# A change to a kernel

A Trainium2 kernel in raw Bass. Each change is traced through the code before it is run; then its result is given, and at the end why.

## The inputs

From the reference program:

~~~python
D_MODEL = 2048
BATCH = 1
SEQ = 256
DEPTH = 1
HG_HEADS = 16
HG_KDIM = 128
HG_VDIM = 128
HG_WIDTH = HG_HEADS * HG_KDIM
HG_CHUNK = 64
ATTN_GROUPS = ((128, 1), (512, 4), (2048, 16))
ATTN_HEADS_PER_GROUP = 4
HEAD_DIM = 128
ATTN_WIDTH = len(ATTN_GROUPS) * ATTN_HEADS_PER_GROUP * HEAD_DIM
ATTN_OUT = ATTN_HEADS_PER_GROUP * HEAD_DIM
ROPE_THETA = 10000.0
D_FF = 5632
CONV_WIDTH = 3
NORM_EPS = 1e-6
NEG_INF = -1e30
IN_COLS = 4 * HG_WIDTH + 3 * ATTN_WIDTH + 2 * D_MODEL
MIX_WIDTH = D_MODEL
LRU_WIDTH = MIX_WIDTH // 2
GMLP_WIDTH = MIX_WIDTH - LRU_WIDTH
IN_WIDTH = 2 * LRU_WIDTH + 2 * GMLP_WIDTH
LRU_HEADS = 8
LRU_HEAD_DIM = LRU_WIDTH // LRU_HEADS
CONV_WIDTH_2 = 4
CONV_LEFT = 2
LRU_C = 8.0
GMLP_HEADS = 8
GMLP_HEAD_DIM = GMLP_WIDTH // GMLP_HEADS
CHUNK = 128
PEER_HEADS = 8
PEER_KEYS = 128
PEER_EXPERTS = PEER_KEYS * PEER_KEYS
PEER_TOPK = 16
PEER_QDIM = 256
PEER_HALF = PEER_QDIM // 2
PEER_BLOCK = 128
EPS = 1e-6
_drawn_inputs = setup_inputs
def setup_inputs(seed=0):
    out = dict(first_inputs(seed))
    for name, value in second_inputs(seed + 1).items():
        if name != "x":
            out[name + "_2"] = value
    return out
def setup_inputs(seed=0):
    import zlib
    import numpy as np
    out = dict(_drawn_inputs(seed))
    spreads = {}
    factors = {'hg_norm_g': 3.499,
     'conv_b': 2.867,
     'lru_b_a_2': 33.788,
     'lru_b_x_2': 20.991,
     'gmlp_ln_g_2': 13.557,
     'gmlp_ln_b_2': 14.663,
     'final_norm_g_2': 7.974,
     'norm2_g': 2.683,
     'ffn_norm_g_2': 3.425}
    for name, (base, spread) in spreads.items():
        noise = np.random.default_rng([zlib.crc32(name.encode()), seed]).standard_normal(out[name].shape)
        drawn = base * np.exp(spread * noise) if base else spread * noise
        out[name] = __import__('jax').numpy.asarray(drawn.astype(out[name].dtype))
    for name, factor in factors.items():
        out[name] = (out[name] * factor).astype(out[name].dtype)
    return out
~~~

## The kernel

This version passes the check below. Parts that the changes do not touch are left out, as marked.

~~~python
import math
from contextlib import ExitStack
import numpy as np
import concourse.bass as bass
from concourse import mybir
F32 = mybir.dt.float32
F32R = mybir.dt.float32r
U32 = mybir.dt.uint32
ALU = mybir.AluOpType
ACT = mybir.ActivationFunctionType
AX = mybir.AxisListType.X
ADD, SUB, MUL = ALU.add, ALU.subtract, ALU.mult
P = 128
T = 256
D = 2048
# ... lines 16 to 43 left out
def shape_constants():
# ... lines 45 to 49 left out
    half = 64
    inv = np.exp(np.float32(-math.log(10000.0)) * np.arange(half, dtype=np.float32) * np.float32(2.0 / 128))
# ... lines 52 to 70 left out
class Once:
    def __init__(self, engine):
        self.engine, self.met = engine, {}
    def wait_ge(self, sem, value):
        if self.met.get(id(sem), 0) < value:
            self.met[id(sem)] = value
            self.engine.wait_ge(sem, value)
# ... lines 78 to 85 left out
    def up(self):
        self.n += 1
        return 1
# ... lines 89 to 92 left out
        before = self.n
# ... lines 94 to 96 left out
class Block:
    def __init__(self, role, weight, c0, kt, src, n=512, tall=False):
        self.role, self.weight, self.c0, self.kt, self.src = role, weight, c0, kt, src
        self.tall, self.n = tall, 256 if tall else n
        self.both = role[0] in ("q", "f", "up", "xr", "gr")
        self.whole = role[0] == "wq"
        self.kc = 8 if tall else 4
        self.half = self.kc // 2 * self.n
# ... lines 105 to 151 left out
class Plan:
    def __init__(self):
# ... lines 154 to 157 left out
        for i, b in enumerate(self.blocks):
            self.at[b.role] = i
            b.first = len(self.subs)
            for k0 in self.k_order(b):
                self.chunks.append((b, k0))
                for half in range(2):
                    self.subs.append((b, k0 + half * (b.kc // 2), len(self.chunks) - 1, half))
# ... lines 165 to 203 left out
        return None if any(b.free is None for b in banks) else max([t] + [b.free for b in banks])
# ... lines 205 to 244 left out
    def convert_upto(self, end):
        while self.next_conv < min(end, self.split_subs):
            s = self.next_conv
            b, _, c, half = self.subs[s]
            if half == 0:
                free = self.lo[2 * (c - NR) + 1] if c >= NR else 0.0
                self.landed[c] = max(self.put("DMA", 2.6, free), free + 5.4)
            hi = self.put("ACT", 0.12 + b.half / 1090, max(self.landed[c], self.taken[s - NS] if s >= NS else 0.0), "convert", s)
            self.lo[s] = self.put("DVE", 0.16 + b.half / 960, hi + 0.1)
# ... lines 254 to 364 left out
        for i, bank in enumerate((self.T0, self.T1)):
# ... lines 366 to 502 left out
    def scan_pair(self, p):
# ... lines 504 to 519 left out
        for hd in (2 * p, 2 * p + 1):
# ... lines 521 to 530 left out
            at["X"] = self.M0.take(1)
# ... lines 532 to 560 left out
    def gates(self, k):
# ... lines 562 to 577 left out
        for i in range(3):
            yield "DVE", lambda: t
            t2 = self.put("DVE", 1.2, t, "lru_square", k, i)
            if i == 1:
                root = t2
        yield "ACT", lambda: root
        t = self.put("ACT", 2.4, root, "lru_root", k)
# ... lines 585 to 625 left out
        bank = (self.M0, self.M1)[h % 2]
# ... lines 627 to 663 left out
        bank = (self.M0, self.M1)[t]
# ... lines 665 to 669 left out
        bank.free = self.done(("sc0", t), self.put("ACT", 0.45, x, "first_keep", t))
# ... lines 671 to 673 left out
    def choose(self, t, h, after=None):
# ... lines 675 to 790 left out
    def lay(self):
# ... lines 792 to 794 left out
        self.add("scale")
# ... lines 796 to 863 left out
            self.resume(self.tasks[0], self.clock["DVE"])
def strided(a, *dims):
    return bass.AP(tensor=a.tensor, offset=a.offset, ap=[list(a.ap[0])] + [list(d) for d in dims])
def program(nc, io, out):
    plan = Plan()
    blocks, subs, chunks = plan.blocks, plan.subs, plan.chunks
    with ExitStack() as ctx:
        def sem(name):
            return ctx.enter_context(nc.semaphore(name))
        top = [16512]
        def at(name, shape, offset, dt=F32):
            return nc.alloc_sbuf_tensor_at(name, [P] + list(shape), dt, offset=offset)
        def low(name, shape, dt=F32):
            t = at(name, shape, top[0], dt)
            top[0] += (int(np.prod(shape)) * 4 + 31) // 32 * 32
            return t
        class Area:
            def __init__(self, start, end):
                self.o, self.end = start, end
            def get(self, name, shape, dt=F32):
                t = at(name, shape, self.o, dt)
                self.o += (int(np.prod(shape)) * 4 + 31) // 32 * 32
                assert self.o <= self.end, (name, self.o, self.end)
                return t
        ident = low("ident", [128])
        cst1 = low("cst1", [65])
        cst2 = low("cst2", [128])
        cw = low("cw", [4, 88])
        iota = low("iota", [16])
        hbufs = [top[0]]
        keep = low("keep", [2, T])
        eps = low("eps", [1])
        lb = low("lb", [16])
        oml = low("oml", [16])
        st6 = low("st6", [2, 4, 6])
        mv = low("mv", [2, 2])
        ms = low("ms", [2])
        sq = low("sq", [2])
# ... lines 902 to 907 stand in the diff
        psp = low("psp", [16])
        hbufs.append(top[0])
        diag = low("diag", [4, 128])
        hb = [at(f"hb{i}", [2, T], o) for i, o in enumerate(hbufs)]
        qs = at("qs", [2, T], hbufs[1])
        xo = top[0]
        X = low("X", [2, D])
        u0 = top[0]
        u = low("u", [2, 16, T], F32R)
        raw0 = top[0]
        raw = low("raw", [NR, 2048])
        wh = low("wh", [NS, 1024], F32R)
        wl = low("wl", [NS, 1024], F32R)
        Z = top[0]
        END = 229344
        u5 = at("u5", [16, T], END - 16384)
        uh, ul = u[:, 0, :, :], u[:, 1, :, :]
        area = Area(Z, END)
        xs = area.get("xs", [2, D])
        E = at("E", [8, 2 * T], xo)
        area = Area(Z, END)
        obh = area.get("obh", [4, T], F32R)
        obl = area.get("obl", [4, T], F32R)
        mo = area.o
        qb = area.get("qb", [4, T])
        kb = area.get("kb", [4, T])
        Gb = area.get("Gb", [4, T])
        vb, gb = [None, None], [None, None]
        vb[1] = area.get("vb1", [2, 512])
        so = area.o
        vb[0] = area.get("vb0", [2, 512])
        gb[0] = area.get("gb0", [2, 512])
        scan_o = area.o
        gb[1] = area.get("gb1", [2, 512])
        hmask = area.get("hmask", [8, P])
        ATb = [area.get(f"AT{i}", [3, P]) for i in range(2)]
        on = area.get("o_n", [2, P])
        junk = area.get("junk", [P])
# ... lines 946 to 1015 left out
        pi = area.get("pi", [2, 16], U32)
        pf = area.get("pf", [2, 16])
        sel = area.get("sel", [2, 16])
        sg8 = area.get("sg8", [1])
        ids = [area.get(f"ids{i}", [128], U32) for i in range(2)]
        gw = [area.get(f"gw{i}", [8, 16]) for i in range(2)]
        dots = [area.get(f"dots{i}", [128]) for i in range(2)]
        qTt = area.get("qTt", [4, T])
        squares = area.get("squares", [512])
        fsum = area.get("fsum", [2, 5])
        kyN = at("kyN", [16, P], Z + 16384)
        Ub += [area.get("Ub1", [D]), at("Ub2", [D], u0), at("Ub3", [D], u0 + 16384)]
        halves_at = [raw0 + 8192 * (NR + i) for i in range(4)]
        place = [u0 + 8192, u0 + 24576, u0, u0 + 16384, Z + 8192]
        place += [raw0 + 8192 * ((plan.split_subs // 2 + i) % NR) for i in range(NR)]
        place += [Z + 24576, halves_at[0], halves_at[2], halves_at[1], halves_at[3]]
        place += [place[i] for i in AGAIN]
        Wb = [at(f"Wb{i}", [2048], place[i]) for i in range(16)]
        first_v = at("first_Vb", [D], place[V_PLACES[0]])
        Vb = [vb0] + [at(f"Vb{i}", [D], place[V_PLACES[i]]) for i in range(1, 10)]
        area = Area(END - 16384, END)
        Vb += [area.get(f"Vb{i}", [D]) for i in range(10, NV)]
        banks = {n: ctx.enter_context(nc.psum_tensor(n, [P, 512], F32))
                 for n in ("W0", "W1", "W2", "W3", "T0", "T1", "M0", "M1")}
        T0, T1, M0, M1 = (banks[n] for n in ("T0", "T1", "M0", "M1"))
        pairs = [(banks["W0"], banks["W1"]), (banks["W2"], banks["W3"])]
        s_raw = [sem(f"raw{i}") for i in range(NR)]
        s_whole = [sem(f"whole{i}") for i in range(16)]
        s_hi, s_lo, s_taken = sem("hi"), sem("lo"), sem("taken")
        s_pair = [sem("pair0"), sem("pair1")]
        s_bank = {n: sem(f"free_{n}") for n in ("T0", "T1", "M0", "M1")}
        s_T0, s_T1, s_M0, s_M1 = (s_bank[n] for n in ("T0", "T1", "M0", "M1"))
        s_act, s_dve = sem("act_order"), sem("dve_order")
        s_x, s_xr = [sem("x0"), sem("x1")], [sem("xr0"), sem("xr1")]
        s_ident, s_st1, s_st2, s_cws, s_iota = (sem(f"ld_{n}") for n in ("ident", "st1", "st2", "cw", "iota"))
        s_cos, s_sin, s_am, s_hm = (sem(f"ld_{n}") for n in ("cos", "sin", "amask", "hmask"))
        s_g1, s_lwa, s_lwx, s_ws, s_lng, s_lnb = (sem(f"ld_{n}") for n in ("g1", "lwa", "lwx", "ws", "lng", "lnb"))
        s_g2, s_key, s_gf = (sem(f"ld_{n}") for n in ("g2", "keys", "gf"))
# ... lines 1054 to 1059 stand in the diff
        s_val, s_sqr, s_hms, s_hrs, s_onT = (sem(f"scan_{n}") for n in ("val", "square", "ms", "rs", "oT"))
        s_gsig, s_qsig, s_qg, s_ln, s_conv = (sem(n) for n in ("g_sig", "q_sig", "q_gated", "ln_f", "conv"))
        s_mix = sem("mix")
        s_cv, s_gelu, s_ab, s_gh, s_g = (sem(n) for n in ("conv0", "gelu", "ab", "gh", "g"))
        s_wsm, s_vn, s_gmx = (sem(n) for n in ("wsm", "vn", "sgu_mm"))
        s_lgate, s_ldec, s_lsq, s_lroot, s_lscan = (sem(f"lru_{n}") for n in ("gate", "decay", "square", "root", "scan"))
        s_ggr, s_xc = sem("ggr"), sem("xc")
        s_xg, s_rb, s_rowm, s_scaled, s_x1 = (sem(n) for n in ("x_gained", "rstd_wide", "row_mm", "scaled", "x_scaled"))
        s_hoa, s_hoh, s_ho = sem("ho_gated"), sem("ho_hi"), sem("ho_lo")
        s_xn, s_kym, s_smm, s_bsub, s_bexp, s_ids, s_gw = (
            sem(n) for n in ("xn", "key_mm", "score_mm", "best", "best_exp", "ids", "gw"))
        s_first = sem("first_head")
        s_u, s_v = [sem(f"u{i}") for i in range(NU)], [sem(f"v{i}") for i in range(NV)]
        s_dot, s_dgelu, s_dact, s_diag, s_spread, s_out = (
            sem(n) for n in ("dot", "dot_gelu", "dot_act", "diag", "spread", "stored"))
        s_half, s_ones, s_gain, s_wide = (sem(n) for n in ("half_spread", "ones", "gain_mm", "gain_wide"))
        s_final, s_fsq, s_fms, s_froot, s_frs, s_yd, s_ya = (
            sem(f"final_{n}") for n in ("x", "square", "sum", "root", "rstd", "y_dve", "y_act"))
        con = io["consts"]
        def cslice(n):
            o, w = CONST[n]
            return con[:, o:o + w]
        def source(c):
            b, k0 = chunks[c]
            w = io[b.weight][0]
            if b.n == 384:
                w = w.rearrange("(k p) n -> p k n", p=P)[:, k0:k0 + b.kc, :]
                return [w[:, :, b.c0 + 512 * g:b.c0 + 512 * g + P] for g in range(3)]
            return w[:, b.c0:b.c0 + b.n].rearrange("(k p) n -> p k n", p=P)[:, k0:k0 + b.kc, :]
        x_dram = io["x"][0].rearrange("(t p) d -> p t d", p=P)
        out_d = out[0].rearrange("(t p) d -> p t d", p=P)
        eu, ev = io["peer_u_2"][0], io["peer_v_2"][0]
        turn_from = {0: xs, 1: mix, 2: X, 3: X, 4: uN, 5: X}
        turn_gain = {0: (cst1, 0), 2: (cst1, 16), 3: (cst2, 0), 5: (cst2, 16)}
        scale_of = {0: 0}
        out_banks = [[M0, M1, T0, T1], [banks[n] for n in ("W0", "W1", "W2", "W3")]]
        CK = [slice(512 * j, 512 * (j + 1)) for j in range(4)]
        def col(k):
# ... lines 1098 to 1125 left out
        def sync(e):
            e = Once(e)
            q = e.engine
            for t in range(2):
                q.dma_start(X[:, t, :], x_dram[:, t, :]).then_inc(s_x[t], 16)
# ... lines 1131 to 1134 left out
            for c in range(first_whole):
# ... lines 1136 to 1139 left out
                dst = raw[:, c % NR, 0:2 * b.half].rearrange("p (k n) -> p k n", n=b.n)
# ... lines 1141 to 1170 left out
            for t in range(2):
                for j in (0, 2, 1, 3):
# ... lines 1173 to 1176 left out
                    q.dma_start(out_d[:, t, CK[j]], X[:, t, CK[j]]).then_inc(s_out, 16)
            e.wait_ge(s_out, 128)
        def tensor(q):
# ... lines 1180 to 1237 left out
            def whole(s, b, k0, n, part):
                i = s // 2 - plan.split_subs // 2
                w = Wb[i][:, s % 2 * b.half:(s % 2 + 1) * b.half].rearrange("p (k n) -> p k n", n=b.n)
# ... lines 1241 to 1283 left out
            def sub(s, part):
# ... lines 1285 to 1290 left out
                H = wh[:, s % NS, 0:b.half].rearrange("p (k n) -> p k n", n=b.n)
                L = wl[:, s % NS, 0:b.half].rearrange("p (k n) -> p k n", n=b.n)
# ... lines 1293 to 1368 left out
            def scan_cross(hd):
                e.wait_ge(s_M0, plan.scan[hd]["X"])
                q.matmul(M0[:, 0:P], E[:, 7, half_of(hd, 0)], E[:, 7, half_of(hd, 1)], start=True, stop=True).then_inc(s_cross, 1)
            def scan_values(hd):
# ... lines 1373 to 1376 left out
                e.wait_ge(s_M0, plan.scan[hd]["X"] + 1)
# ... lines 1378 to 1434 left out
            def gain():
                e.wait_ge(s_gf, 16)
                e.wait_ge(s_ones, 1)
                e.wait_ge(*pair_done(("wq", 6)))
                e.wait_ge(*pair_done(("wq", 7)))
                for j in range(4):
                    i = q.matmul(out_banks[1][j][:, :], squares[0:1, 0:P], gf[0:1, CK[j]], start=True, stop=True)
                i.then_inc(s_gain, 1)
            def spread(n):
                t, k = divmod(n, 128)
                if n == 0:
                    for bank in (plan.T0, plan.T1, plan.M0, plan.M1):
                        e.wait_ge(s_bank[bank.name], bank.n)
                if n == 128:
                    e.wait_ge(s_wide, 4)
                r = SPREADS.index(n)
                e.wait_ge(s_diag, r + 1)
                e.wait_ge(s_v[n % NV], 16 * (n // NV + 1))
                for j in (0, 1) if n in HALVES else range(4):
                    i = q.matmul(out_banks[t][j][:, :], diag[:, r % 4, :], v_row(n)[:, CK[j]], start=k == 0,
                                 stop=k == 127 or n == LAST_WHOLE and j > 1)
                    if n == 255 and j == 0:
                        i.then_inc(s_half, 1)
                i.then_inc(s_spread, 1)
            walk({"setup": setup, "turn_vectors": turn_vectors, "turn": turn, "sub": sub, "first": first, "first_scores": first_scores,
                  "rope_turn": rope_turn,
                  "attn_scores": attn_scores, "attn_turn": attn_turn, "attn_values": attn_values,
                  "scan_levels": scan_levels, "scan_cross": scan_cross, "scan_values": scan_values,
                  "scan_turn": scan_turn, "row": row, "turn_ws": turn_ws, "lru_gate": lru_gate, "sgu_mix": sgu_mix,
                  "turn_keys": turn_keys, "key_scores": key_scores, "gain": gain, "spread": spread})
        def scalar(q):
            e = Once(q)
            me = Tally()
            table = [""]
            def logs():
                if table[0] != "logs":
                    q.preload_act_table_set("natural_log_exp_and_others")
                table[0] = "logs"
            def setup():
                q.dma_start(ident[:, :], cslice("ident")).then_inc(s_ident, 16)
# ... lines 1475 to 1480 stand in the diff
                    src = io["gmlp_b_s_2"][0] if src is None else src.rearrange("o (k p) -> (o k) p", p=P)
                    q.dma_start(st2[r0:r0 + src.shape[0], :], src).then_inc(s_st2, 16)
# ... lines 1483 to 1490 stand in the diff
            def feed():
                q.preload_act_table(ACT.Sqrt)
                root(2, ms)
# ... lines 1494 to 1502 stand in the diff
                    return
                name, before = plan.uT[ep, k // 2]
                if ep in (2, 3):
                    e.wait_ge(s_taken, last_of("u0" if ep == 2 else "u2"))
                e.wait_ge(s_uT, turned_at(ep, k))
                if ep not in turn_gain:
                    v = banks[name][:, :].rearrange("p (k t) -> p k t", k=2)
                    q.activation(u1h[k // 4][:, k % 4:k % 4 + 2, :], v, ACT.Copy).then_inc(s_bank[name], 1)
                    return
                gain, g0 = turn_gain[ep]
                e.wait_ge(s_kept, 1 if gain is cst1 else 3)
                if ep == 5:
                    q.activation(u5[:, k, :], banks[name][:, 0:T], ACT.Copy, scale=gain[:, g0 + k:g0 + k + 1]).then_inc(s_bank[name], 1)
                    return
                q.activation(uh[:, k, :], banks[name][:, 0:T], ACT.Copy, scale=gain[:, g0 + k:g0 + k + 1])
                q.activation(uh[:, k + 1, :], banks[name][:, T:2 * T], ACT.Copy,
                             scale=gain[:, g0 + k + 1:g0 + k + 2]).then_inc(s_bank[name], 1)
            def bounds():
                e.wait_ge(s_lbt, 1)
                q.activation(lb[:, :], lbt[:, :], ACT.Sigmoid)
                q.activation(oml[:, :], lbt[:, :], ACT.Sigmoid, scale=-1.0).then_inc(s_lb, 1)
                e.wait_ge(s_sp0, 1)
                q.activation(sa[1][:, :], sa[0][:, :], ACT.Exp).then_inc(s_sp1, 1)
            def convert(s):
                b, _, c, half = subs[s]
                r = raw[:, c % NR, half * b.half:(half + 1) * b.half]
                e.wait_ge(s_raw[c % NR], 16 * plan.parts[c])
                if s >= NS:
                    e.wait_ge(s_taken, s - NS + 1)
                q.activation(wh[:, s % NS, 0:b.half], r, ACT.Copy).then_inc(s_hi, 1)
            def out(n, *half):
                b = blocks[n]
                what, *k = b.role
                pr = pairs[n % 2]
                if not b.both:
                    e.wait_ge(s_taken, b.end)
                if what == "v":
                    if k[0]:
# ... lines 1541 to 1556 left out
                elif what == "gate_b":
                    e.wait_ge(s_T1, plan.ob_done)
                    table[0] = "sigmoid"
                    for i in range(2):
                        q.activation(XB[:, i, CK[k[0]]], pr[i][:, :], ACT.Sigmoid).then_inc(s_pair[n % 2], 1)
# ... lines 1562 to 1569 left out
                elif what == "gv":
                    for i in range(2):
                        e.wait_ge(s_rb, 2)
                        q.activation(vN[:, i, CK[k[0]]], pr[i][:, :], ACT.Gelu_apprx_tanh,
                                     scale=rr[:, i:i + 1]).then_inc(s_pair[n % 2], 1)
                elif what == "gu":
                    for i in range(2):
                        e.wait_ge(s_rb, 2)
                        q.activation(uN[:, i, CK[k[0]]], pr[i][:, :], ACT.Gelu_apprx_tanh,
                                     scale=rr[:, i:i + 1]).then_inc(s_pair[n % 2], 1)
# ... lines 1580 to 1585 left out
            def up_tap(ab, j):
# ... lines 1587 to 1592 left out
                for i in range(2):
                    c = 44 * ab + 2 * j + i
                    q.activation(y[:, i, :], hb[ab][:, i, :], ACT.Identity, scale=cw[:, 2, c:c + 1],
# ... lines 1596 to 1603 left out
            def conv_start(b):
                e.wait_ge(s_scaled, 44 + b + 1)
                for i in range(2):
                    h = 2 * b + i
                    q.activation(xc[:, h, :], hb[b % 2][:, i, :], ACT.Identity, scale=cst2[:, 48 + h:49 + h],
# ... lines 1609 to 1626 left out
            def f_log(p):
# ... lines 1628 to 1630 left out
                q.activation(of_pair(kb, p), of_pair(Gb, p), ACT.Sigmoid, scale=-1.0)
# ... lines 1632 to 1634 left out
                for slot, hd in slots:
                    q.activation(kb[:, slot, :], kb[:, slot, :], ACT.Copy, scale=oml[:, hd:hd + 1])
                logs()
                for slot, hd in slots:
                    i = q.activation(Gb[:, slot, :], Gb[:, slot, :], ACT.Ln, scale=oml[:, hd:hd + 1], bias=lb[:, hd:hd + 1])
                i.then_inc(s_ln, 1)
            def attn_exp(n):
# ... lines 1642 to 1645 left out
                q.activation(S[:, 0:w], S[:, 0:w], ACT.Exp, scale=SCALE, bias=sm[:, n, 1:2],
                             accum_out=sm[:, n, 2:3]).then_inc(s_pexp, 1)
# ... lines 1648 to 1665 left out
            def scan_square(hd):
                e.wait_ge(s_val, hd + 1)
                h2 = hs[:, hd % 2, :, :]
                q.activation(junk[:, :], T0[:, col(1)], ACT.Square, accum_out=h2[:, 0, 0:1]).then_inc(s_act, me.up())
                e.wait_ge(s_act, me.n)
                q.activation(junk[:, :], T0[:, col(2)], ACT.Square, accum_out=h2[:, 1, 0:1]).then_inc(s_sqr, 1)
            def scan_root(hd):
# ... lines 1673 to 1677 left out
                q.activation(h2[:, :, 1], h2[:, :, 1], ACT.Exp, scale=-0.5).then_inc(s_hrs, 1)
            def scan_out(hd):
# ... lines 1680 to 1683 left out
                q.activation(oah[hd // 8][:, hd % 8, :], T1[:, 0:T], ACT.Copy, scale=cst1[:, 64:65]).then_inc(s_T1, 1)
            def second():
                for r in range(4, 8):
                    root(r, ms)
# ... lines 1688 to 1690 left out
            def scale_x():
                e.wait_ge(s_uT, turned_at(3, 14))
                e.wait_ge(s_rb, 2)
                for t in range(2):
                    q.activation(X[:, t, :], X[:, t, :], ACT.Copy, scale=rf[:, t:t + 1]).then_inc(s_x1, 1)
# ... lines 1696 to 1700 left out
            def gmlp_stat():
                for i in range(2):
                    e.wait_ge(s_ms, 8 + i + 1)
                    q.activation(sq[:, i:i + 1], mv[:, i, 1:2], ACT.Sqrt, bias=eps[:, 0:1]).then_inc(s_root, 1)
# ... lines 1705 to 1712 left out
            def lru_decay(k):
# ... lines 1714 to 1717 left out
                for g in range(4):
                    q.activation(A_[:, g, :], R_[:, g, :], ACT.Exp, scale=nsp[:, w0 + g:w0 + g + 1])
                    i = q.activation(H_[:, g, :], R_[:, g, :], ACT.Tanh, scale=psp[:, w0 + g:w0 + g + 1])
                i.then_inc(s_ldec, 1)
            def lru_root(k):
                e.wait_ge(s_lsq, k + 1)
                q.activation(R_[:, :, :], R_[:, :, :], ACT.Sqrt).then_inc(s_lroot, 1)
# ... lines 1725 to 1734 left out
            def peer():
                root(10, ms)
                root(11, ms)
# ... lines 1738 to 1751 left out
            def first_keep(t):
# ... lines 1753 to 1755 left out
                q.activation(sc[:, 0, t, :, :], banks[name][:, 0:T].rearrange("p (h q) -> p h q", h=2),
                             ACT.Copy, scale=rstd[:, t:t + 1]).then_inc(s_bank[name], 1)
            def keep_scores(h):
# ... lines 1759 to 1761 left out
                for t in range(2):
                    i = q.activation(sc[:, h, t, :, :],
                                     banks[name][:, T * t:T * t + T].rearrange("p (h q) -> p h q", h=2),
                                     ACT.Copy, scale=rstd[:, t:t + 1])
                i.then_inc(s_bank[name], 1)
            def top_weights(t, h):
                v = gw[t][:, h, :]
                e.wait_ge(s_bsub, 8 * t + h + 1)
                q.activation(v, v, ACT.Exp, accum_out=sg8[:, 0:1]).then_inc(s_bexp, 1)
# ... lines 1771 to 1775 left out
            def spread(n):
# ... lines 1777 to 1781 left out
                q.activation(diag[:, r % 4, :], ident[:, :], ACT.Copy, scale=dots[t][:, k:k + 1]).then_inc(s_diag, 1)
            def gain():
                e.wait_ge(s_gain, 1)
                for j in range(4):
                    q.activation(gf[:, CK[j]], out_banks[1][j][:, :], ACT.Copy).then_inc(s_wide, 1)
            def finish(t):
                q.preload_act_table(ACT.Sqrt)
                for i, j in enumerate((2, 3, 0, 1) if t else range(4)):
                    e.wait_ge(s_final, 4 * t + i + 1)
                    if t or i:
                        e.wait_ge(s_act, me.n)
                    square = q.activation(squares[:, :], X[:, t, CK[j]], ACT.Square, accum_out=fsum[:, t, j:j + 1])
                    if i < 3:
                        square.then_inc(s_act, me.up())
                square.then_inc(s_fsq, 1)
                e.wait_ge(s_fms, t + 1)
                q.activation(fsum[:, t, 4:5], fsum[:, t, 4:5], ACT.Sqrt, scale=1.0 / D, bias=eps[:, 0:1]).then_inc(s_froot, 1)
                e.wait_ge(s_frs, t + 1)
                for j in (2, 3):
                    q.activation(X[:, t, CK[j]], xn[:, t, CK[j]], ACT.Copy, scale=rstd[:, t:t + 1]).then_inc(s_ya, 1)
            walk({"setup": setup, "scale": scale, "feed": feed, "turn": turn, "bounds": bounds, "convert": convert, "out": out,
                  "up_tap": up_tap, "up_gelu": up_gelu, "up_high": up_high, "conv_start": conv_start, "gr_gelu": gr_gelu, "rope_keep": rope_keep, "q_sigmoid": q_sigmoid, "f_log": f_log, "attn_exp": attn_exp, "attn_turned": attn_turned,
                  "attn_out": attn_out, "scan_exp": scan_exp, "scan_crossed": scan_crossed, "scan_square": scan_square,
                  "scan_root": scan_root, "scan_out": scan_out, "second": second, "row": row, "scale_x": scale_x, "turn_ws": turn_ws,
                  "gmlp_stat": gmlp_stat, "lru_sigmoid": lru_sigmoid, "lru_decay": lru_decay, "lru_root": lru_root,
                  "a_hi": a_hi, "turn_hi": turn_hi, "peer": peer, "turn_keys": turn_keys, "first_out": first_out, "first_keep": first_keep,
                  "keep_scores": keep_scores,
                  "top_weights": top_weights, "weigh": weigh, "gain": gain, "spread": spread, "finish": finish, "close": lambda: finish(1)})
        def vector(q):
            e = Once(q)
            me = Tally()
            def stats(t, j, src):
                q.bn_stats(st6[:, t, j, :], src).then_inc(s_dve, me.up())
            def square_of(t, st, into):
                e.wait_ge(s_dve, me.n)
                q.bn_aggr(mv[:, t, :], st[:, t, 0:4, :].rearrange("p a b -> p (a b)")).then_inc(s_dve, me.up())
                e.wait_ge(s_dve, me.n)
                return q.scalar_tensor_tensor(into[:, t:t + 1], mv[:, t, 0:1], mv[:, t, 0:1], mv[:, t, 1:2], MUL, ADD)
            def mean_square(t):
                square_of(t, st6, ms).then_inc(s_ms, 1)
            def inverse(r):
                t = r % 2
# ... lines 1824 to 1833 stand in the diff
            def turn_vectors():
                e.wait_ge(s_turned, 2)
                q.tensor_copy(cst2[:, :], banks["W2"][:, 64:192]).then_inc(s_kept, 1)
                e.wait_ge(s_turned, 3)
                q.tensor_copy(cw[:, :, :], banks["W3"][:, 0:352].rearrange("p (o k) -> p o k", o=4)).then_inc(s_kept, 1)
            def feed():
                for t in range(2):
                    mean_square(t)
                for t in range(2):
                    inverse(2 + t)
# ... lines 1844 to 1853 stand in the diff
            def turn_hi(ep, k):
                name, before = plan.uT[ep, k // 2]
                e.wait_ge(s_bank[name], before + 1)
                q.tensor_tensor(u4[:, 1, k - 8:k - 6, :], banks[name][:, :].rearrange("p (k t) -> p k t", k=2),
                                u4[:, 0, k - 8:k - 6, :].bitcast(F32), SUB).then_inc(s_bank[name], 1)
            def turn(ep, k):
                if ep == 4:
                    return
                name, before = plan.uT[ep, k // 2]
                e.wait_ge(s_bank[name], before + 1)
                if ep not in turn_gain:
                    v = banks[name][:, :].rearrange("p (k t) -> p k t", k=2)
                    high = u1h[k // 4][:, k % 4:k % 4 + 2, :].bitcast(F32)
                    q.tensor_tensor(u1l[k // 4][:, k % 4:k % 4 + 2, :], v, high, SUB).then_inc(s_bank[name], 1)
                    return
                gain, g0 = turn_gain[ep]
                e.wait_ge(s_kept, 1 if gain is cst1 else 3)
                if ep == 5:
                    q.tensor_scalar(u5[:, k + 1, :], banks[name][:, T:2 * T], gain[:, g0 + k + 1:g0 + k + 2], None, MUL).then_inc(s_bank[name], 1)
                    return
                q.scalar_tensor_tensor(ul[:, k, :], banks[name][:, 0:T], gain[:, g0 + k:g0 + k + 1],
                                       uh[:, k, :].bitcast(F32), MUL, SUB)
                q.scalar_tensor_tensor(ul[:, k + 1, :], banks[name][:, T:2 * T], gain[:, g0 + k + 1:g0 + k + 2],
                                       uh[:, k + 1, :].bitcast(F32), MUL, SUB).then_inc(s_bank[name], 1)
            def bounds():
                e.wait_ge(s_kept, 3)
                q.tensor_tensor(lbt[:, :], cst1[:, 32:48], cst1[:, 48:64], SUB).then_inc(s_lbt, 1)
                lam = cst2[:, 112:128]
                q.tensor_scalar(sa[0][:, :], lam, -1.0, None, MUL).then_inc(s_dve, me.up())
                e.wait_ge(s_dve, me.n)
                q.tensor_tensor(sa[0][:, :], lam, sa[0][:, :], ALU.min).then_inc(s_sp0, 1)
                e.wait_ge(s_sp1, 1)
                q.tensor_scalar(sa[2][:, :], sa[1][:, :], 2.0, None, ADD).then_inc(s_dve, me.up())
                e.wait_ge(s_dve, me.n)
                q.reciprocal(sa[3][:, :], sa[2][:, :]).then_inc(s_dve, me.up())
                e.wait_ge(s_dve, me.n)
                q.tensor_tensor(sa[2][:, :], sa[1][:, :], sa[3][:, :], MUL).then_inc(s_dve, me.up())
                e.wait_ge(s_dve, me.n)
                q.tensor_tensor(sa[3][:, :], sa[2][:, :], sa[2][:, :], MUL).then_inc(s_dve, me.up())
                e.wait_ge(s_dve, me.n)
                q.tensor_scalar(sa[4][:, :], sa[3][:, :], 2.0 / 17, 2.0 / 15, MUL, ADD).then_inc(s_dve, me.up())
                for c in (13, 11, 9, 7, 5, 3, 1):
# ... lines 1896 to 1898 left out
                    q.tensor_scalar(sa[4][:, :], sa[4][:, :], 2.0 / c, None, ADD).then_inc(s_dve, me.up())
# ... lines 1900 to 1903 left out
                q.tensor_tensor(sa[4][:, :], sa[4][:, :], sa[0][:, :], ADD).then_inc(s_dve, me.up())
# ... lines 1905 to 1907 left out
            def convert(s):
                b, _, c, half = subs[s]
                r = raw[:, c % NR, half * b.half:(half + 1) * b.half]
                e.wait_ge(s_hi, s + 1)
                q.tensor_tensor(wl[:, s % NS, 0:b.half], r, wh[:, s % NS, 0:b.half].bitcast(F32), SUB).then_inc(s_lo, 1)
            def whole(n, into):
                e.wait_ge(s_taken, blocks[n].end)
                for i in range(2):
                    b = pairs[n % 2][i]
                    q.tensor_reduce(into[:, i, :], b[:, :].rearrange("p (a t) -> p t a", a=2), AX, ADD).then_inc(s_pair[n % 2], 1)
# ... lines 1918 to 1921 left out
            def conv3(h, y, c0, cv0):
                for i in range(2):
                    c = c0 + i
                    e.wait_ge(s_cv, cv0 + i + 1)
                    q.scalar_tensor_tensor(y[:, i, 1:T], h[:, i, 0:T - 1], cw[:, 1, c:c + 1], y[:, i, 1:T],
                                           MUL, ADD).then_inc(s_dve, me.up())
                    e.wait_ge(s_dve, me.n)
                    q.scalar_tensor_tensor(y[:, i, 2:T], h[:, i, 0:T - 2], cw[:, 0, c:c + 1], y[:, i, 2:T],
                                           MUL, ADD).then_inc(s_conv, 1)
            def out(n, *half):
# ... lines 1932 to 1934 left out
                if what == "rope":
                    (d, hg), i = k, half[0]
# ... lines 1937 to 1952 left out
                    q.tensor_tensor(r2[i][:, :], r1[:, :], r2[i][:, :], ADD).then_inc(s_rope, 1)
                elif what == "proj_b":
                    e.wait_ge(*pair_done(("gate_b", k[0])))
                    e.wait_ge(s_taken, b.end)
                    for i in range(2):
                        x = XB[:, i, CK[k[0]]]
                        q.tensor_tensor(x, pr[i][:, :], x, MUL).then_inc(s_pair[n % 2], 1)
                elif what == "proj_a":
                    i = half[0]
                    e.wait_ge(*pair_done(("gate_a", k[0])))
                    e.wait_ge(s_taken, b.end)
                    m = mix[:, i, CK[k[0]]]
                    q.tensor_tensor(m, pr[i][:, :], sg[k[0]][:, i, :], MUL).then_inc(s_pair[n % 2], 1)
                    e.wait_ge(s_pair[n % 2], plan.pair[n] + i + 1)
                    q.tensor_tensor(m, m, XB[:, i, CK[k[0]]], ADD).then_inc(s_mix, 1)
                elif what == "res":
                    m, j = k
                    e.wait_ge(s_taken, b.end)
                    for i in range(2):
# ... lines 1972 to 1975 left out
                        x = X[:, i, CK[j]]
                        q.tensor_tensor(x, pr[i][:, :], x, ADD).then_inc(s_pair[n % 2], 1)
                        if m < 2:
                            e.wait_ge(s_pair[n % 2], plan.pair[n] + i + 1)
                            stats(i, j, x)
                        if m == 1:
                            e.wait_ge(s_g1, 16)
                            q.tensor_tensor(x, x, g1[:, CK[j]], MUL).then_inc(s_xg, 1)
                    for i in range(2 if m == 2 else 0):
                        e.wait_ge(s_pair[n % 2], plan.pair[n] + i + 1)
                        stats(i, j, X[:, i, CK[j]])
                    for i in range(2 if m == 1 else 0):
                        e.wait_ge(s_xg, 2 * j + i + 1)
                        q.bn_stats(st6b[:, i, j, :], X[:, i, CK[j]]).then_inc(s_dve, me.up())
# ... lines 1990 to 2008 left out
                elif what == "gv":
                    for i in range(2):
                        e.wait_ge(s_pair[n % 2], plan.pair[n] + i + 1)
                        stats(i, k[0], vN[:, i, CK[k[0]]])
# ... lines 2013 to 2023 left out
            def conv_rest(b):
                for i in range(2):
# ... lines 2026 to 2029 left out
                    q.scalar_tensor_tensor(y[:, 1:T], p[:, 0:T - 1], wk[1], y[:, 1:T], MUL, ADD).then_inc(s_dve, me.up())
                    e.wait_ge(s_dve, me.n)
                    q.scalar_tensor_tensor(y[:, 2:T], p[:, 0:T - 2], wk[0], y[:, 2:T], MUL, ADD).then_inc(s_dve, me.up())
                    e.wait_ge(s_dve, me.n)
                    q.scalar_tensor_tensor(y[:, 0:T - 1], p[:, 1:T], wk[3], y[:, 0:T - 1], MUL, ADD).then_inc(s_xc, 1)
# ... lines 2035 to 2044 left out
            def attn_mask(n):
# ... lines 2046 to 2053 left out
                if t == 0:
                    q.tensor_tensor(sv, M0[:, 0:3 * w].rearrange("p (g s) -> p g s", g=3), amask[:, 0, :, 0:w], ADD).then_inc(s_M0, 1)
                else:
                    q.tensor_tensor(sv[:, 0:2, :], M0[:, :].rearrange("p (g s) -> p g s", g=2), amask[:, 1, 0:2, :], ADD).then_inc(s_M0, 1)
                    q.tensor_tensor(sv[:, 2, :], M1[:, 0:w], amask[:, 1, 2, :], ADD).then_inc(s_M1, 1)
# ... lines 2059 to 2083 left out
            def scan_rel(p, lv0):
                G = of_pair(Gb, p)
                if lv0 == 0:
                    e.wait_ge(s_set, 3)
                    e.wait_ge(s_ln, p + 1)
                    q.tensor_tensor_scan(G, keep[:, :, :].rearrange("p a t -> p (a t)"), G, 0.0, MUL, ADD).then_inc(s_dve, me.up())
# ... lines 2090 to 2129 left out
            def scan_mean(hd):
                x_ = hs[:, hd % 2, :, 0]
                e.wait_ge(s_sqr, hd + 1)
                q.tensor_scalar(x_, x_, 1.0 / P, EPS, MUL, ADD).then_inc(s_hms, 1)
            def scan_norm(hd):
# ... lines 2135 to 2143 left out
                q.tensor_scalar(w_, w_, -0.5, 1.5, MUL, ADD).then_inc(s_dve, me.up())
# ... lines 2145 to 2155 left out
            def second():
                for t in range(2):
                    mean_square(t)
                for t in range(2):
                    square_of(t, st6b, ms2).then_inc(s_dve, me.up())
                for t in range(2):
                    inverse(4 + t)
# ... lines 2163 to 2168 left out
                q.tensor_copy(ms[:, :], ms2[:, :]).then_inc(s_ms, 2)
                for t in range(2):
                    inverse(6 + t)
# ... lines 2172 to 2175 left out
            def gmlp_stat():
                for i in range(2):
                    e.wait_ge(s_dve, me.n)
                    q.bn_aggr(mv[:, i, :], st6[:, i, 0:2, :].rearrange("p a b -> p (a b)")).then_inc(s_ms, 1)
            def gmlp_norm(i, j):
                v = vN[:, i, :]
                if j == 0:
                    inverse(8 + i)
                    e.wait_ge(s_ms, 8 + i + 1)
                    e.wait_ge(s_rstd, 8 + i + 1)
                    q.tensor_scalar(v, v, mv[:, i, 0:1], rstd[:, i:i + 1], SUB, MUL).then_inc(s_dve, me.up())
# ... lines 2187 to 2190 left out
                else:
                    e.wait_ge(s_lnb, 16)
                    e.wait_ge(s_dve, me.n)
                    q.tensor_tensor(v, v, lnb[:, :], ADD).then_inc(s_vn, 1)
            def lru_square(k, i):
# ... lines 2196 to 2199 left out
                elif i == 1:
                    e.wait_ge(s_dve, me.n)
                    q.scalar_tensor_tensor(R_[:, :, :], R_[:, :, :], 1.0, H_[:, :, :], ADD, MUL).then_inc(s_lsq, 1)
                else:
                    q.tensor_tensor(I_[:, :, :], I_[:, :, :], xc[:, hb:hb + 4, :], MUL).then_inc(s_dve, me.up())
            def lru_scan(k, i):
# ... lines 2206 to 2210 left out
                elif i == 1:
                    e.wait_ge(s_dve, me.n)
                    for g in range(4):
                        if dr == 0:
                            m = q.tensor_tensor_scan(ho[:, hb + g, :], A_[:, g, :], R_[:, g, :], 0.0, MUL, ADD)
                        else:
                            m = q.tensor_tensor_scan(H_[:, g, :][:, ::-1], A_[:, g, :][:, ::-1], R_[:, g, :][:, ::-1], 0.0, MUL, ADD)
# ... lines 2218 to 2221 left out
                else:
                    e.wait_ge(s_dve, me.n)
                    q.tensor_tensor(ho[:, hb:hb + 4, :], ho[:, hb:hb + 4, :], H_[:, :, :], ADD).then_inc(s_lscan, 1)
            def sgu_out(i, h0):
# ... lines 2226 to 2228 left out
                for g in range(4):
                    h = h0 + g
                    u = uN[:, i, col(h)]
                    m = q.scalar_tensor_tensor(u, T1[:, col(g)], cst2[:, 72 + h:73 + h], u, ADD, MUL)
# ... lines 2233 to 2242 left out
            def peer():
                for t in range(2):
                    mean_square(t)
                for t in range(2):
                    inverse(10 + t)
            def xn_part(t, j):
# ... lines 2249 to 2252 left out
                q.scalar_tensor_tensor(xn[:, t, CK[j]], X[:, t, CK[j]], rstd[:, t:t + 1], g2[:, CK[j]],
# ... lines 2254 to 2265 left out
            def top_sides(t, h):
# ... lines 2267 to 2272 left out
                q.tensor_tensor(cand[:, :, :], strided(tsv[:, 0, :], [1, 16], [0, 16]),
                                strided(tsv[:, 1, :], [0, 16], [1, 16]), ADD).then_inc(s_dve, me.up())
            def top_pairs(t, h):
                top16(cand[:, :, :].rearrange("p a b -> p (a b)"), bs[:, :], pos[:, :])
            def top_ids(t, h):
# ... lines 2278 to 2289 left out
                q.tensor_reduce(sel[:, :, :], oneh[:, :, :, :], AX, ADD).then_inc(s_dve, me.up())
                e.wait_ge(s_dve, me.n)
                q.scalar_tensor_tensor(sel[:, 0, :], sel[:, 0, :], 128.0, sel[:, 1, :], MUL, ADD).then_inc(s_dve, me.up())
# ... lines 2293 to 2301 left out
            def dot(n):
# ... lines 2303 to 2307 left out
                q.tensor_tensor_reduce(U[:, :], U[:, :], xn[:, t, :], 1.0, 0.0, MUL, ADD, dots[t][:, k:k + 1]).then_inc(s_dot, 1)
# ... lines 2309 to 2314 left out
            def aside(n):
# ... lines 2316 to 2319 left out
                q.scalar_tensor_tensor(X[:, t, :], v_row(n)[:, :], dots[t][:, k:k + 1], X[:, t, :], MUL, ADD).then_inc(s_dve, me.up())
            def gain():
                q.memset(squares[0:1, 0:P], 1.0).then_inc(s_ones, 1)
            def finish(t):
                e.wait_ge(s_spread, 128 * (t + 1))
                e.wait_ge(s_dve, me.n)
                for j in range(4):
                    x = X[:, t, CK[j]]
                    q.tensor_tensor(x, out_banks[t][j][:, :], x, ADD).then_inc(s_final, 1)
                e.wait_ge(s_wide, 4)
                e.wait_ge(s_dot, 128 * (t + 1))
                for j in range(4):
                    e.wait_ge(s_final, 4 * t + j + 1)
                    q.tensor_tensor(xn[:, t, CK[j]], X[:, t, CK[j]], gf[:, CK[j]], MUL).then_inc(s_dve, me.up())
                e.wait_ge(s_fsq, t + 1)
                q.tensor_reduce(fsum[:, t, 4:5], fsum[:, t, 0:4], AX, ADD).then_inc(s_fms, 1)
# ... lines 2336 to 2338 left out
                for j in (0, 1):
                    q.tensor_scalar(X[:, t, CK[j]], xn[:, t, CK[j]], rstd[:, t:t + 1], None, MUL).then_inc(s_yd, 1)
            def close():
                e.wait_ge(s_wide, 4)
                for n in HALVES:
# ... lines 2344 to 2347 left out
                    for j in (2, 3):
                        i = q.scalar_tensor_tensor(X[:, 1, CK[j]], v_row(n)[:, CK[j]], dots[1][:, k:k + 1], X[:, 1, CK[j]], MUL, ADD)
# ... lines 2350 to 2353 left out
                    if n == HALVES[0]:
                        e.wait_ge(s_spread, SPREADS.index(LAST_WHOLE) + 1)
                        e.wait_ge(s_dve, me.n)
                        for j in (2, 3):
                            q.tensor_tensor(X[:, 1, CK[j]], out_banks[1][j][:, :], X[:, 1, CK[j]], ADD).then_inc(s_dve, me.up())
                for j in (0, 1):
                    if j:
                        e.wait_ge(s_spread, len(SPREADS))
                    else:
                        e.wait_ge(s_half, 1)
                    q.tensor_tensor(X[:, 1, CK[j]], out_banks[1][j][:, :], X[:, 1, CK[j]], ADD).then_inc(s_final, 1)
                for i, j in enumerate((2, 3)):
                    e.wait_ge(s_final, 5 + i)
                    q.tensor_tensor(xn[:, 1, CK[j]], X[:, 1, CK[j]], gf[:, CK[j]], MUL).then_inc(s_dve, me.up())
                e.wait_ge(s_fsq, 2)
                q.tensor_reduce(fsum[:, 1, 4:5], fsum[:, 1, 0:4], AX, ADD).then_inc(s_fms, 1)
# ... lines 2370 to 2372 left out
                for j in (0, 1):
                    q.scalar_tensor_tensor(X[:, 1, CK[j]], X[:, 1, CK[j]], rstd[:, 1:2], gf[:, CK[j]], MUL, MUL).then_inc(s_yd, 1)
            walk({"stats_x": stats_x, "turn_g1": turn_g1, "turn_vectors": turn_vectors, "scale": scale, "feed": feed, "turn": turn,
# ... lines 2376 to 2382 left out
        def gpsimd(q):
            e = Once(q)
            def setup():
                q.memset(keep[:, :, :], 1.0).then_inc(s_set, 1)
                q.memset(eps[:, :], EPS).then_inc(s_set, 1)
                e.wait_ge(s_set, 1)
                q.memset(keep[:, 1, 0:1], 0.0).then_inc(s_set, 1)
# ... lines 2390 to 2393 left out
            def reload():
                e.wait_ge(s_cross, 16)
                for t in range(2):
                    q.dma_start(X[:, t, :], x_dram[:, t, :]).then_inc(s_xr[t], 16)
# ... lines 2398 to 2458 left out
~~~

## The check

Each version is built for the chip and then run in the instruction-level simulator with its race detector on. The run must end, and the outputs must be finite and agree with the reference within bounds. A version can fail by a data race, a semaphore race, a deadlock, NaN or inf, wrong values, a read of memory that it has not written, or a refusal by the build. The simulator fills memory that was never written with NaN and refuses most reads of bytes that still belong to an earlier tile. The race detector takes semaphore waits and drains, with what follows from them, as order. Queue order serves between TensorE's matmuls and transposes, except in the row-tile case below; on another engine it does not order a compute instruction's write after an earlier compute instruction's read, whatever the distance. It also counts as data races, when nothing orders them, two engines on one PSUM bank and 32-partition quadrant, reads included; two matmuls from different row tiles of one tiling mode into one bank and quadrant; and two Pool instructions in which different Q7 cores both read or both write the same 16 partitions, the cores being counted from each operand's start partition. A wait on an engine's compute instruction covers its earlier compute instructions. Most reads of SBUF or PSUM bytes last written under another tensor's name are refused, padding included.

## Change 1, to the kernel above

~~~diff
--- before.py
+++ after.py
@@ -902,6 +902,7 @@
         rstd = low("rstd", [2])
         st6b = low("st6b", [2, 4, 6])
         ms2 = low("ms2", [2])
+        half = low("half", [1])
         rf = low("rf", [2])
         rr = low("rr", [2])
         nsp = low("nsp", [16])
@@ -1054,6 +1055,7 @@
         s_set, s_kept, s_turned, s_lbt, s_lb = sem("set"), sem("kept"), sem("turned"), sem("lbt"), sem("lb")
         s_sp0, s_sp1, s_nsp = sem("sp_min"), sem("sp_exp"), sem("nsp")
         s_ms, s_root, s_rstd, s_xsa, s_xsd = sem("ms"), sem("root"), sem("rstd"), sem("xs_act"), sem("xs_dve")
+        s_half = sem("half_squared")
         s_uT, s_rope, s_ropeT = sem("uT"), sem("rope"), sem("ropeT")
         s_score, s_smax, s_pexp, s_prob, s_probT, s_pv = (sem(f"attn_{n}") for n in ("score", "max", "exp", "prob", "probT", "pv"))
         s_rel, s_rexp, s_kq, s_level, s_cross = (sem(f"scan_{n}") for n in ("rel", "exp", "kq", "level", "cross"))
@@ -1475,6 +1477,8 @@
                 for r0, nm in ((0, "norm1_g"), (16, "norm2_g"), (32, "hg_lb_param"), (64, "hg_norm_g")):
                     src = io[nm].rearrange("o (k p) -> (o k) p", p=P)
                     q.dma_start(st1[r0:r0 + src.shape[0], :], src).then_inc(s_st1, 16)
+                e.wait_ge(s_set, 2)
+                q.preload_act_table(ACT.Sqrt)
                 for r0, src in ((0, io["mix_norm_g_2"]), (16, io["ffn_norm_g_2"]), (32, io["conv_w_2"][0]),
                                 (64, io["conv_b_2"]), (72, None), (80, io["lru_b_a_2"][0]),
                                 (96, io["lru_b_x_2"][0]), (112, io["lru_lambda_2"][0])):
@@ -1483,8 +1487,6 @@
                 q.dma_start(cws[0:88, 0:3, :], io["conv_w"][0].rearrange("o (k p) -> k o p", p=P)).then_inc(s_cws, 16)
                 q.dma_start(cws[0:88, 3, :], io["conv_b"][0].rearrange("(k p) -> k p", p=P)).then_inc(s_cws, 16)
                 q.dma_start(iota[:, :], cslice("iota")).then_inc(s_iota, 16)
-                e.wait_ge(s_set, 2)
-                q.preload_act_table(ACT.Sqrt)
             def root(r, src):
                 e.wait_ge(s_ms, r + 1)
                 q.activation(sq[:, r % 2:r % 2 + 1], src[:, r % 2:r % 2 + 1], ACT.Sqrt, bias=eps[:, 0:1]).then_inc(s_root, 1)
@@ -1494,9 +1496,12 @@
                 root(3, ms)
             def scale():
                 root(0, ms)
-                root(1, ms)
+                e.wait_ge(s_x[1], 16)
+                q.activation(xs[:, 1, 1024:2048], X[:, 1, 1024:2048], ACT.Square, scale=2048 ** -0.5, accum_out=half[:, 0:1]).then_inc(s_half, 1)
                 e.wait_ge(s_rstd, 1)
                 for j in range(4):
+                    if j == 1:
+                        root(1, ms)
                     q.activation(xs[:, 0, CK[j]], X[:, 0, CK[j]], ACT.Copy, scale=rstd[:, 0:1]).then_inc(s_xsa, 1)
             def turn(ep, k):
                 if ep == 4:
@@ -1824,10 +1829,14 @@
                 e.wait_ge(s_root, r + 1)
                 q.reciprocal(rstd[:, t:t + 1], sq[:, t:t + 1]).then_inc(s_rstd, 1)
             def stats_x():
-                for t in range(2):
-                    e.wait_ge(s_x[t], 16)
-                    for j in range(4):
-                        stats(t, j, X[:, t, CK[j]])
+                e.wait_ge(s_x[0], 16)
+                for j in range(4):
+                    stats(0, j, X[:, 0, CK[j]])
+                mean_square(0)
+                inverse(0)
+                e.wait_ge(s_x[1], 16)
+                for j in range(2):
+                    stats(1, j, X[:, 1, CK[j]])
             def turn_g1():
                 e.wait_ge(s_turned, 1)
                 q.tensor_copy(cst1[:, :], banks["W0"][:, 0:65]).then_inc(s_kept, 1)
@@ -1844,10 +1853,14 @@
                 e.wait_ge(s_rstd, 4)
                 q.tensor_copy(rbs[0][:, :, :], strided(rstd[:, :], [1, 2], [0, P])).then_inc(s_rb, 1)
             def scale():
-                for t in range(2):
-                    mean_square(t)
-                for t in range(2):
-                    inverse(t)
+                e.wait_ge(s_dve, me.n)
+                q.bn_aggr(mv[:, 1, :], st6[:, 1, 0:2, :].rearrange("p a b -> p (a b)")).then_inc(s_dve, me.up())
+                e.wait_ge(s_dve, me.n)
+                q.scalar_tensor_tensor(ms[:, 1:2], mv[:, 1, 0:1], mv[:, 1, 0:1], mv[:, 1, 1:2], MUL, ADD).then_inc(s_dve, me.up())
+                e.wait_ge(s_dve, me.n)
+                e.wait_ge(s_half, 1)
+                q.scalar_tensor_tensor(ms[:, 1:2], ms[:, 1:2], 0.5, half[:, 0:1], MUL, ADD).then_inc(s_ms, 1)
+                inverse(1)
                 e.wait_ge(s_rstd, 2)
                 for j in range(4):
                     q.tensor_scalar(xs[:, 1, CK[j]], X[:, 1, CK[j]], rstd[:, 1:2], None, MUL).then_inc(s_xsd, 1)
~~~

### Trace

**Step 1. The hunks in order.**
- 902: adds `half`, a [128,1] fp32 tile padded to 32 B. Every later `low` address moves up by 32 B.
- 1054: adds `s_half = sem("half_squared")`.
- 1475 and 1483: the ACT wait on `s_set` 2 and the Sqrt table preload move ahead of the `st2`, `cws` and `iota` DMAs.
- 1494, ACT `scale`: a Square of `X[:, 1, 1024:2048]` into `xs[:, 1, 1024:2048]` with a sum into `half`, +1 on `s_half`. `root(1, ms)` moves to before the copy of j = 1.
- 1824, DVE `stats_x`: four chunks of token tile 0, then `mean_square(0)` and `inverse(0)`, then two chunks of tile 1.
- 1844, DVE `scale`: aggregates two chunks of tile 1, joins them with `half`, increments `s_ms`, then `inverse(1)`.

**Step 2. The space and the name `half`.** The small tiles only shift by 32 B, and the base stays a multiple of 32. `NR` and `NS` are in left-out lines, so the total up to `END` cannot be formed. `convert` has `b, _, c, half = subs[s]` and `out(n, *half)` has a parameter, both local to their functions. ACT `scale` and DVE `scale` bind no `half` of their own, so they reach the new tile. Its writer is the Square's `accum_out`, under that same name.

**Step 3. The moved preload.** `s_set` reaches 2 from two gpsimd memsets, `keep` and `eps`, and neither waits on ACT. The DMAs now issued after it are merely later. No cycle arises here.

**Step 4. Does the new handshake deadlock?** DVE `stats_x` sends `s_ms` = 1, then `inverse(0)` waits `s_root` ≥ 1. ACT `scale` begins with `root(0, ms)`, which needs only `s_ms` ≥ 1, and then gives `s_root` = 1. DVE takes the reciprocal and gives `s_rstd` = 1. ACT waits `s_x[1]` ≥ 16, squares, waits `s_rstd` ≥ 1 and copies j = 0. At j = 1 it waits `s_ms` ≥ 2. DVE `scale` supplies that after the wait on `s_half`, whose increment ACT made before. Then `s_root` = 2 releases `inverse(1)`. In the printed ACT table of tasks, only `setup` is evidently ahead of `scale`, so this chain closes.

**Step 5. Is the arithmetic right?** The Square has scale 2048^-0.5, so `half` = (sum of squares of 1024 elements)/2048. DVE forms mean² + variance over the first 1024 elements, which is their mean square, and multiplies it by 0.5. The sum of both is the mean square over 2048. Square is in the 1-ULP filler group, and `scan_square` also uses a Square with an accumulator. All operands are in SBUF, with [P,1] scalars.

**Step 6. Are the new writes ordered?** The Square writes `xs[:, 1, 1024:2048]`, and DVE later writes `xs[:, 1, CK[2]]` and `CK[3]`. DVE has passed `e.wait_ge(s_half, 1)` by then, which covers the Square's completion. `ms[:, 1:2]` is rewritten after `e.wait_ge(s_dve, me.n)`. `root(0)` touches column 0 only. The aggregation waits for the two `bn_stats` through `s_dve`. These accesses are ordered.

**Step 7. Which semaphore is `s_half`?** The new line binds `s_half` to "half_squared". Some lines below, the unchanged code runs `s_half, s_ones, s_gain, s_wide = (sem(n) for n in ("half_spread", "ones", "gain_mm", "gain_wide"))` in the same function, `program`. That rebinds the name before any engine function is called. The closures look the name up when they run, so all of them take "half_spread"; "half_squared" is never used. The early handshake still works, since increment and wait share one semaphore, 0 → 1.

**Step 8. What does the older user of that semaphore see?** Tensor `spread(n)` has `if n == 255 and j == 0: i.then_inc(s_half, 1)`, marking the last matmul into `out_banks[1][0]`, which is bank W0. DVE `close` for j = 0 has `e.wait_ge(s_half, 1)`, then `q.tensor_tensor(X[:, 1, CK[j]], out_banks[1][j][:, :], X[:, 1, CK[j]], ADD)`. The value is now 1 since the start of the kernel, and the PE's increment would bring it to 2. Moreover `Once.wait_ge` emits a wait only if `self.met.get(id(sem), 0) < value`; DVE's `e` recorded 1 for this semaphore in `scale`. With 1 < 1 false, no wait instruction is emitted in `close` at all.

**Step 9. Does another wait cover the read of W0?** Before it, `close` waits `s_wide` ≥ 4, which concerns the gain spread before n = 128, and at `HALVES[0]` waits `s_spread` ≥ `SPREADS.index(LAST_WHOLE) + 1`. The latter covers spreads up to `LAST_WHOLE`. The `HALVES` spreads still write j in (0, 1), i.e. W0 and W1, and n = 255 writes W0 last (`stop=k == 127`). The wait for `len(SPREADS)` stands under `if j:`, after the W0 read. Lines 2344 to 2347 and 2350 to 2353 are left out. The printed waits give no edge from the n = 255 matmul of W0 to the DVE read. DVE queue order orders nothing against PE. PE write against VectorE read on one bank and quadrant is what the Trainium skill's PSUM page calls a collision that the hardware does not arbitrate, so a wait on the writer is needed.

**Step 10. Is it also a semaphore race?** The ACT increment comes first, and DVE's `scale` waits for it. The PE increment depends on `diag` and `dots` computed far later, after that wait. Only one emitted wait uses the semaphore, and the second increment cannot meet it early. So the semaphore itself stays ordered.

**Step 11. Weighing.** Space, table, handshake, arithmetic and the early buffers show no fault. The reused Python name removes the wait that guarded W0 at the end of `close`. The missing edge exists on every schedule, so a detector that takes waits and drains, with what follows from them, as order should report the DVE read of W0 against the matmul of spread 255. Wrong values could follow from it but come after. The forecast is a data race on a PSUM bank.

Verdict before the run: it fails with a data race (chance of passing: 4 in 100).

### Result

The version failed with a data race.

~~~text
PsumBankConflict: PSUM bank conflict (core 0): DVE READ(W0) and the earlier PE WRITE(W0) both use PSUM bank 0, partitions 0-31, and nothing orders them: the earlier instruction is PE instruction #11815 and engine DVE is only synchronized with PE instructions through #11810.
Prior Instruction I-14979 :  PE Matmult wait:S[v3]>=352 out=[dt.float32@W0_set:[[512, 128], [1, 512]]] in=[dt.float32@Vb3_212_set:[[2048, 128], [1, 512]], dt.float32@diag_70_set+128:[[512, 128], [1, 128]]] start_tensor_calc=False stop_tensor_calc=True tile_size=(128, 128) tile_position=(0, 0)  update:S[half_spread]++1
Current Instruction I-24386 : DVE TensorTensor out=[dt.float32@X_74_set+2048:[[4096, 128], [1, 512]]] in=[dt.float32@W0_set:[[512, 128], [1, 512]], dt.float32@X_74_set+2048:[[4096, 128], [1, 512]]] op=AluOpType.add  update:S[final_x]++1
~~~

## Trying a fix

Steps 7 to 9 found this. PE #11815, incrementing `half_spread`, is spread 255's W0 matmul; DVE, covered through #11810, reads W0 in `close`, where `Once` dropped the wait. The repair must give the Square handshake its own name, restoring one event per semaphore.

~~~diff
--- before.py
+++ after.py
@@ -1056,5 +1056,5 @@
         s_sp0, s_sp1, s_nsp = sem("sp_min"), sem("sp_exp"), sem("nsp")
         s_ms, s_root, s_rstd, s_xsa, s_xsd = sem("ms"), sem("root"), sem("rstd"), sem("xs_act"), sem("xs_dve")
-        s_half = sem("half_squared")
+        s_hsq = sem("half_squared")
         s_uT, s_rope, s_ropeT = sem("uT"), sem("rope"), sem("ropeT")
         s_score, s_smax, s_pexp, s_prob, s_probT, s_pv = (sem(f"attn_{n}") for n in ("score", "max", "exp", "prob", "probT", "pv"))
@@ -1498,5 +1498,5 @@
                 root(0, ms)
                 e.wait_ge(s_x[1], 16)
-                q.activation(xs[:, 1, 1024:2048], X[:, 1, 1024:2048], ACT.Square, scale=2048 ** -0.5, accum_out=half[:, 0:1]).then_inc(s_half, 1)
+                q.activation(xs[:, 1, 1024:2048], X[:, 1, 1024:2048], ACT.Square, scale=2048 ** -0.5, accum_out=half[:, 0:1]).then_inc(s_hsq, 1)
                 e.wait_ge(s_rstd, 1)
                 for j in range(4):
@@ -1859,5 +1859,5 @@
                 q.scalar_tensor_tensor(ms[:, 1:2], mv[:, 1, 0:1], mv[:, 1, 0:1], mv[:, 1, 1:2], MUL, ADD).then_inc(s_dve, me.up())
                 e.wait_ge(s_dve, me.n)
-                e.wait_ge(s_half, 1)
+                e.wait_ge(s_hsq, 1)
                 q.scalar_tensor_tensor(ms[:, 1:2], ms[:, 1:2], 0.5, half[:, 0:1], MUL, ADD).then_inc(s_ms, 1)
                 inverse(1)
~~~

With `s_hsq` separate, `half_spread` stays 0 until the matmul of spread 255, and `Once` emits the wait in `close`, which orders the W0 read. The number of semaphores is unchanged, since "half_squared" was already allocated, and the space is too. The early handshake ran without complaint up to that read. What remains is the tail of `close` and the comparison of values; the mean square was checked in step 5, so the risk is small. Chance of passing: 94 in 100.

The patched version passed the check.

The patched version passed, though it was not run on a chip: the separate name brings back the wait on W0 in `close`, and no further fault showed behind it. The patch cures the fault. It gives up no part of the change and adds no order beyond the wait that the kernel had before. The three lines work only together. Renaming the later tuple's `s_half` and its uses, of which two are printed, should mend it as well; that was not run.

## Why change 1 failed

The rule comes from the stated check: a PE write and a DVE read of one PSUM bank and quadrant need a wait between them, and the queues of two engines give none. Before the change only the PE raised this semaphore, so the wait in `close` held. A chip is exposed too (not run): the PSUM page says the hardware does not arbitrate such a collision, and an early read could also miss the last product.

The trace in hindsight. Steps 7 to 9 decided it. The message confirms the missing edge and settles step 9's doubt about the left-out lines of `close`: they add nothing that reaches the matmul of spread 255. Step 5's "Square is in the 1-ULP filler group" is only half supported: the page lists square under ULP budget 1, but the fillers that this page, the one on ScalarE, names are relu, copy, identity and abs. Step 4's "only `setup` is evidently ahead of `scale`" was a guess, since the printed table maps names to functions and the task order stands in left-out lines. The patched version keeps the same handshake, placement and arithmetic, and its pass agrees with the conclusions of steps 3 to 6.

To carry over. When a change adds a semaphore to a long function with closures, search the whole function for any other binding of that name, earlier or later. Where waits pass through a cache like `Once`, a second wait by the same engine on one semaphore, at a value already met, emits no wait at all. Without the cache the wait in `close` would not have held either, because the Square had already brought the count to 1.
